# A change to a kernel

A Trainium2 kernel in raw Bass. Each change is traced through the code before it is run; then its result is given, and at the end why.

## The inputs

From the reference program:

~~~python
D_MODEL = 1024
BATCH = 1
SEQ = 512
DEPTH = 2
CHUNK = 64
N_A_LAYERS = DEPTH // 2
N_B_LAYERS = DEPTH - N_A_LAYERS
A_HEADS = 8
A_DQK = D_MODEL // 16
A_DV = D_MODEL // 8
A_QK = A_HEADS * A_DQK
A_V = A_HEADS * A_DV
A_IN = 2 * A_QK + 2 * A_V + 2 * A_HEADS
B_HEADS = 16
B_DH = D_MODEL // B_HEADS
B_DIM = B_HEADS * B_DH
LEFT_CHUNKS = 8
BAND = (LEFT_CHUNKS + 1) * CHUNK
MAX_REL = 256
N_REL = 2 * MAX_REL + 1
D_FF = -(-8 * D_MODEL // (3 * 256)) * 256
EPS = 1e-6
NEG_INIT = -1e30
DEPTH_2 = 1
HEAD_DIM = 64
DA_HEADS = 4
DA_QK = DA_HEADS * 2 * HEAD_DIM
DA_V = DA_HEADS * 2 * HEAD_DIM
NA_HEADS = 8
NA_W = NA_HEADS * HEAD_DIM
GRID_W = 64
NA_ROWS = 8
NA_COLS = 16
Q_BLOCK = 128
D_FF_2 = int(math.ceil(8 * D_MODEL / 3 / 256) * 256)
IN_COLS = 2 * DA_QK + DA_V + 3 * NA_W + 2 * D_MODEL
NEG = -1e30
_drawn_inputs = setup_inputs
def setup_inputs(seed=0):
    out = dict(first_inputs(seed))
    for name, value in second_inputs(seed + 1).items():
        if name != "x":
            out[name + "_2"] = value
    return out
def setup_inputs(seed=0):
    import zlib
    import numpy as np
    out = dict(_drawn_inputs(seed))
    spreads = {}
    factors = {'b_rel_bias': 3.807,
     'kv_norm_g': 3.245,
     'lambda_q1_2': 8.0,
     'subln_w_2': 3.631,
     'rpb_2': 4.007,
     'post_mix_w_2': 3.373,
     'pre_ffn_w_2': 3.435,
     'post_ffn_w_2': 4.84}
    for name, (base, spread) in spreads.items():
        noise = np.random.default_rng([zlib.crc32(name.encode()), seed]).standard_normal(out[name].shape)
        drawn = base * np.exp(spread * noise) if base else spread * noise
        out[name] = __import__('jax').numpy.asarray(drawn.astype(out[name].dtype))
    for name, factor in factors.items():
        out[name] = (out[name] * factor).astype(out[name].dtype)
    return out
~~~

## The kernel

This version passes the check below. Parts that the changes do not touch are left out, as marked.

~~~python
import math
from contextlib import ExitStack
import concourse.bass as bass
from concourse import mybir
F32 = mybir.dt.float32
F32R = mybir.dt.float32r
ACT = mybir.ActivationFunctionType
ALU = mybir.AluOpType
P = 128
S = 512
D = 1024
DT = D // P
# ... lines 13 to 28 left out
SLOT = 8 * 256
(MIX0, FFN0, KVN, MIX1, FFN1, FINAL, PREMIX, POSTMIX, PREFFN, POSTFFN) = (8 * i for i in range(10))
GHEAD, BGATE2, SUBLN, NGAIN = 80, 88, 104, 105
FINPRE = NGAIN
EXT = 640
RPW = 127
NRO = 14
class Stage:
    def __init__(self, name, kind, blocks, kt=DT):
        self.name, self.kind, self.blocks, self.kt = name, kind, blocks, kt
def plan():
    st = {}
    def add(name, kind, blocks, kt=DT, squares=False):
        st[name] = Stage(name, kind, blocks, kt)
        st[name].squares = squares
# ... lines 44 to 66 left out
        for half, kt in enumerate(HALVES):
# ... lines 68 to 73 left out
        x.b0, x.h0, x.r0, x.s0 = b, h, r, s
# ... lines 75 to 86 left out
        self.blocks = [(st[n], i) for n in names for i in range(st[n].blocks)]
# ... lines 88 to 104 left out
        last = self.first + len(self.blocks)
# ... lines 106 to 118 left out
def build(nc, x, a_w_in, a_b_gate, a_g_head, a_w_out, b_w_q, b_rel_bias, b_w_o, kv_norm_g, w_kv,
# ... lines 120 to 122 left out
    st = plan()
    blocks = [s for s in st.values() for _ in range(s.blocks)]
# ... lines 125 to 127 left out
    with ExitStack() as ctx:
        def sem(name):
            return ctx.enter_context(nc.semaphore(name))
# ... lines 131 to 133 left out
        ones = sb("ones", [P, P])
        gains = sb("gains", [P, NGAIN + DT])
        ss = sb("ss", [P, S])
        rs = sb("rs", [P, S])
# ... lines 138 to 143 left out
        eps = sb("eps", [P, 2])
        stage = sb("stage", [P, 2, SLOT])
        wh = sb("wh", [P, 2, SLOT], F32R)
        wl = sb("wl", [P, 2, SLOT], F32R)
        res = sb("res", [P, DT, S])
        xh = sb("xh", [P, DT, S], F32R)
        xl = sb("xl", [P, DT, S], F32R)
# ... lines 151 to 153 left out
        def at(name, kb, shape, dt=F32):
            return nc.alloc_sbuf_tensor_at(name, shape, dt, offset=region_base + int(kb * KB))
        work = at("work", 64, [P, 4, S])
# ... lines 157 to 160 left out
        x2h = at("x2h", 72, [P, DT, S], F32R)
        x2l = at("x2l", 88, [P, DT, S], F32R)
# ... lines 163 to 212 left out
        yaw = at("yaw", 96, [P, 4, S])
        ybh = at("ybh", 24, [P, 4, S], F32R)
        ybl = at("ybl", 32, [P, 4, S], F32R)
        za = at("za", 0, [P, DT, S])
# ... lines 217 to 222 stand in the diff
        w_loaded = [sem("w_loaded0"), sem("w_loaded1")]
        w_hi, w_lo = sem("w_hi"), sem("w_lo")
        mm_done = sem("mm_done")
        block_out = sem("block_out")
        n_hi, n_lo = sem("n_hi"), sem("n_lo")
        norm_sum = sem("norm_sum")
        norm_root, norm_rs, ss_zero = sem("norm_root"), sem("norm_rs"), sem("ss_zero")
        sq_src, tile_sq, ss_added = sem("sq_src"), sem("tile_sq"), sem("ss_added")
        tile_sq2, ss2_added, fin_step, fin_root, fin_res = (
            sem(n) for n in ("tile_sq2", "ss2_added", "fin_step", "fin_root", "fin_res"))
        rst_t, rst_ready, h_in = sem("rst_t"), sem("rst_ready"), sem("h_in")
        h_sig, h_act, h_full, h_hi, h_lo = sem("h_sig"), sem("h_act"), sem("h_full"), sem("h_hi"), sem("h_lo")
        m_in, m_sig, m_a, m_sum, m_hi, m_lo = (sem(n) for n in ("m_in", "m_sig", "m_a", "m_sum", "m_hi", "m_lo"))
        x_in, small_in, gate_in = sem("x_in"), sem("small_in"), sem("gate_in")
        tab_in, tab_step, tab_out = sem("tab_in"), sem("tab_step"), sem("tab_out")
        relb_in, relb_ready = [sem("relb_in0"), sem("relb_in1")], sem("relb_ready")
        q_hi, q_lo = sem("q_hi"), sem("q_lo")
        rpt_in, rpt_ready = [sem("rpt_in0"), sem("rpt_in1")], sem("rpt_ready")
        const = sem("const")
        gain_t, gain_out, gain_ready = sem("gain_t"), sem("gain_out"), sem("gain_ready")
        xt_done, xt_out = sem("xt_done"), sem("xt_out")
        wg_hi, wg_lo, g_done, g_step, g_act = sem("wg_hi"), sem("wg_lo"), sem("g_done"), sem("g_step"), sem("g_act")
        gf_in, u_t, u_ready = sem("gf_in"), sem("u_t"), sem("u_ready")
        lam_step, lam_exp, lam_mm = sem("lam_step"), sem("lam_exp"), sem("lam_mm")
        o_step, o_ready = sem("o_step"), sem("o_ready")
        a_gm, a_s, a_d, a_mask, a_p = (sem(n) for n in ("a_gm", "a_s", "a_d", "a_mask", "a_p"))
        a_pv, a_abs, a_max, a_r, a_hs, a_sq, a_ss, a_ln, a_t, a_f, a_y, a_yt, a_hi, a_lo = (
            sem(n) for n in ("a_pv", "a_abs", "a_max", "a_r", "a_hs", "a_sq", "a_ss", "a_ln", "a_t", "a_f",
                             "a_y", "a_yt", "a_hi", "a_lo"))
        s_done, s_biased, s_exp, s_inv, s_prob = (sem(n) for n in ("s_done", "s_biased", "s_exp", "s_inv", "s_prob"))
# ... lines 253 to 267 stand in the diff
            if n - start > 1:
                with eng.Fori(start, n) as j:
                    step(j, 0)
                    step(j, 1)
# ... lines 272 to 276 left out
        def _(sp):
            def sources(name, i):
# ... lines 279 to 287 left out
                if s.kind == "down":
                    f, half = int(name[4]), int(name[5])
# ... lines 290 to 323 left out
            def load_neighbour_bias(p):
# ... lines 325 to 328 left out
                for a in range(2):
                    for half in range(2):
                        src = bass.AP(rp_dram.tensor, (15 * (2 * p + a) + 1 - half) * RPW,
                                      [[1, GRID_W], [RPW, NRO], [1, GRID_W]])
                        sp.dma_start(rpt[64 * half:64 * half + 64, p % 2, a], src).then_inc(rpt_in[p % 2], 16)
            def load_pair_bias(p):
# ... lines 335 to 338 left out
                src = bass.AP(ext_dram.tensor, 2 * p * EXT, [[1, P], [EXT, 2], [1, S]])
# ... lines 340 to 458 left out
        def _(act):
            def split(pair, b, par, n, merges=0):
                act.wait_ge(w_loaded[par], (pair + 1) * 32 + merges * 16)
                if not isinstance(b, int) or b >= 2:
                    act.wait_ge(mm_done, b - 1)
                nc.scalar.copy(wh[:, par, 0:n], stage[:, par, 0:n]).then_inc(w_hi, 1)
            def part_hi(which, t, src):
                n, hi, lo, gain = SPLIT[which]
                nc.scalar.activation(hi[:, bass.ds(t, 1), :], src, ACT.Identity,
                                     scale=gains[:, bass.ds(t + gain, 1)]).then_inc(n_hi, 1)
            def outputs(name, b, i, par):
                two = st[name].kind != "down"
                act.wait_ge(block_out, b + 1)
                for a in range(2 if two else 1):
                    t = 2 * i + a if two else i
                    buf = 2 * par + a if two else par
                    tile = {"C_out": mixed, "down21": acc}.get(name, res)[:, bass.ds(t, 1), :]
# ... lines 476 to 480 left out
                    if name == "down01":
                        nc.scalar.activation(x2h[:, bass.ds(t, 1), :], tile, ACT.Identity,
                                             scale=gains[:, bass.ds(t + MIX1, 1)]).then_inc(q_hi, 1)
                    nc.scalar.activation(work[:, buf:buf + 1, :], tile, ACT.Square).then_inc(tile_sq, 1)
                    if name == "down21":
                        nc.scalar.activation(post[:, bass.ds(t, 1), :], tile, ACT.Identity,
                                             scale=gains[:, bass.ds(t + POSTFFN, 1)]).then_inc(post_ready, 1)
                    if name == "down11":
                        nc.scalar.activation(work[:, 2 + par:3 + par, :], tile, ACT.Square,
                                             scale=gains[:, bass.ds(t + FINAL, 1)]).then_inc(tile_sq2, 1)
            def epilogue(name, b, i, par):
                s = st[name]
                if s.kind == "up":
                    t = s.h0 + i
                    act.wait_ge(h_in, t + 1)
                    nc.scalar.activation(work[:, 1, :], work[:, 0, :], ACT.Sigmoid).then_inc(h_sig, 1)
                    act.wait_ge(h_full, t + 1)
                    nc.scalar.copy(hidh[:, bass.ds(i, 1), :], work[:, 2 + par:3 + par, :]).then_inc(h_hi, 1)
                elif s.squares:
                    outputs(name, b, i, par)
            def merge_epilogue(j, par):
                act.wait_ge(m_in, j + 1)
                nc.scalar.activation(work[:, 2 * par, :], work[:, 2 * par, :], ACT.Sigmoid,
                                     bias=gains[:, bass.ds(j + BGATE2 + DT, 1)]).then_inc(m_sig, 1)
                nc.scalar.activation(za[:, bass.ds(j, 1), :], za[:, bass.ds(j, 1), :], ACT.Sigmoid,
                                     bias=gains[:, bass.ds(j + BGATE2, 1)]).then_inc(m_sig, 1)
                act.wait_ge(m_sum, j + 1)
                nc.scalar.copy(mgh[:, bass.ds(j, 1), :], work[:, 2 * par + 1:2 * par + 2, :]).then_inc(m_hi, 1)
            def merges_before(s, j):
# ... lines 510 to 516 stand in the diff
                    split(s.b0 // 2 + j + par, b + 1, 1 - par, weights_of(s), merges_before(s, j + par))
                    if norm and isinstance(j, int) and j == par == 0:
                        norm()
                    finish(j, par)
                def finish(j, par):
                    if s.kind == "merge":
                        merge_epilogue(2 * j + par, par)
# ... lines 524 to 530 stand in the diff
                step(last, 0)
                if s.next:
                    split(s.next.b0 // 2, s.next.b0, 0, weights_of(s.next), merges_before(s.next, 0))
                finish(last, 1)
            def split_of(b):
                s = blocks[b]
                split(b // 2, b, b % 2, weights_of(s), merges_before(s, (b - s.b0) // 2))
            def gate_logarithm(b):
                c = int(blocks[b].name[3])
                z = og[:, 2 * c:2 * c + 2].rearrange("p h t n -> p (h t n)")
                tmp = otmp[:, :, :].rearrange("p t n -> p (t n)")
                act.wait_ge(block_out, b + 1)
# ... lines 543 to 546 left out
                nc.scalar.activation(tmp, tmp, ACT.Exp, scale=-1.0).then_inc(o_step, 1)
                act.wait_ge(o_step, 3 * c + 2)
                nc.scalar.activation(tmp, tmp, ACT.Ln, bias=1.0).then_inc(o_step, 1)
            def attention_a():
# ... lines 551 to 573 left out
                for s in range(len(A_RATE)):
                    p, j = divmod(s, A_PHASES)
                    if j == 0 and p >= 1:
# ... lines 577 to 582 left out
                        for i in range(2 * TT):
                            nc.scalar.activation(hq[:, i, :], og[:, 2 * p - 2 + i // TT, i % TT, :], ACT.Exp,
                                                 bias=hss[:, i:i + 1]).then_inc(a_f, 1)
                    if j == 0 and p < A_PAIRS:
                        if p >= 1:
                            act.wait_ge(a_pv, p)
                        for t in range(TT):
                            for a in range(2):
                                e = 2 * p + a
                                act.wait_ge(a_gm, e + 1)
                                nc.scalar.activation(pt[:, a, t, 0:S - t * P], psum[:, 6 + a, t * P:S], ACT.Exp,
                                                     bias=ut[:, t, e:e + 1], scale=-1.0).then_inc(a_d, 1)
                    if j == 1 and p >= 1:
                        for a in range(2):
                            e = 2 * p - 2 + a
                            act.wait_ge(a_yt, e + 1)
                            nc.scalar.activation(ygh[:, e, :], psum[:, 4 + a, :], ACT.Identity,
                                                 scale=gains[:, GHEAD + e:GHEAD + e + 1]).then_inc(a_hi, 1)
# ... lines 601 to 613 left out
            def attention_b():
# ... lines 615 to 622 left out
                for s in range(B_STEPS + 2):
# ... lines 624 to 632 left out
                    if 0 <= u < B_STEPS:
# ... lines 634 to 637 left out
                        for a in range(2):
                            act.wait_ge(t_done, 2 * u + a + 1)
                            nc.scalar.copy(bpt[:, a, 0:n, qt * P:(qt + 1) * P],
                                           psum[:, 6, 0:n * P].rearrange("p (k q) -> p k q", q=P)).then_inc(t_out, 1)
                    if s % TT == 1 and s > TT:
                        p = s // TT - 1
                        act.wait_ge(pv_done, p + 1)
                        nc.scalar.copy(yh[:, p, :], psum[:, 7, :]).then_inc(y_hi, 1)
                    for b in b_stream.splits(s):
                        split_of(b)
                linear("B_outB")
            def root(k):
                act.wait_ge(norm_sum, k + 1)
# ... lines 651 to 659 stand in the diff
                        t, a = divmod(i, 2)
                        act.wait_ge(rt_done, i + 1)
                        nc.scalar.copy(result[:, t, 512 * a:512 * a + 512], psum[:, 4 + i % 2, :]).then_inc(rt_out, 1)
# ... lines 663 to 668 stand in the diff
            def attention_c():
                first = st["C_qa0"].b0
                split_of(first + 1)
                root(4)
                act.wait_ge(fin_step, 2)
                nc.scalar.activation(work[:, 0, :], work[:, 0, :], ACT.Sqrt, bias=eps[:, 0:1]).then_inc(fin_root, 1)
# ... lines 675 to 680 left out
                for s in range(C_STEPS + 2):
# ... lines 682 to 688 left out
                    n, part = divmod(s, TT)
# ... lines 690 to 726 left out
            for t in range(DT):
                if t >= 2:
                    act.wait_ge(xt_done, t + 1)
                    nc.scalar.copy(res[:, t, :], psum[:, 4 + t % 2, :]).then_inc(xt_out, 1)
# ... lines 731 to 733 left out
                part_hi("x", t, res[:, t:t + 1, :])
                if t >= 4:
                    act.wait_ge(ss_added, t - 3)
                nc.scalar.activation(work[:, t % 4, :], res[:, t, :], ACT.Square).then_inc(tile_sq, 1)
            split(0, 0, 0, SLOT)
            act.wait_ge(const, 6)
            attention_a()
            feed_forward(0)
            attention_b()
# ... lines 743 to 758 stand in the diff
        def _(dve):
            vec = nc.vector
            def split(b, par, n):
                dve.wait_ge(w_hi, b + 1)
                vec.tensor_tensor(wl[:, par, 0:n], stage[:, par, 0:n], wh[:, par, 0:n].bitcast(F32),
# ... lines 764 to 770 stand in the diff
            def part_lo(which, t, src):
                n, hi, lo, gain = SPLIT[which]
                dve.wait_ge(n_hi, t + DT * n + 1)
                vec.scalar_tensor_tensor(out=lo[:, bass.ds(t, 1), :], in0=src, scalar=gains[:, bass.ds(t + gain, 1)],
                                         in1=hi[:, bass.ds(t, 1), :].bitcast(F32),
                                         op0=ALU.mult, op1=ALU.subtract).then_inc(n_lo, 1)
            def outputs(name, i, par, two):
                for a in range(2 if two else 1):
# ... lines 779 to 781 left out
                    if name == "down01":
                        dve.wait_ge(q_hi, t + 1)
                        vec.scalar_tensor_tensor(out=x2l[:, bass.ds(t, 1), :], in0=res[:, bass.ds(t, 1), :],
                                                 scalar=gains[:, bass.ds(t + MIX1, 1)],
                                                 in1=x2h[:, bass.ds(t, 1), :].bitcast(F32),
                                                 op0=ALU.mult, op1=ALU.subtract).then_inc(q_lo, 1)
# ... lines 788 to 792 left out
            def epilogue(name, b, i, par):
# ... lines 794 to 845 left out
                elif s.kind == "down":
                    f, half = int(name[4]), int(name[5])
# ... lines 848 to 850 left out
                    if f == 2 and half == 0:
                        vec.tensor_copy(r, ps[:, 0:1, :]).then_inc(block_out, 1)
                    else:
                        vec.tensor_tensor(r, r, ps[:, 0:1, :], ALU.add).then_inc(block_out, 1)
                    if half == 1:
                        outputs(name, i, par, False)
            def merge_epilogue(b, j, par):
                z, total = work[:, 2 * par, :], work[:, 2 * par + 1, :]
                a = za[:, bass.ds(j, 1), :]
                dve.wait_ge(mm_done, b + 1)
                vec.tensor_tensor(z, psum[:, 4 * par, :], rs[:, :], ALU.mult).then_inc(m_in, 1)
                dve.wait_ge(m_sig, 2 * (j + 1))
                vec.tensor_tensor(a, a, psum[:, 4 * par + 1:4 * par + 2, :], ALU.mult).then_inc(m_a, 1)
                vec.tensor_tensor(z, z, psum[:, 4 * par + 2, :], ALU.mult).then_inc(block_out, 1)
                dve.wait_ge(m_a, j + 1)
                dve.wait_ge(block_out, b + 1)
                vec.tensor_tensor(total.unsqueeze(1), a, z.unsqueeze(1), ALU.add).then_inc(m_sum, 1)
# ... lines 868 to 874 stand in the diff
                    if norm and isinstance(j, int) and j == par == 0:
                        norm()
                    finish(j, par)
                def finish(j, par):
                    b = s.b0 + 2 * j + par
                    if s.kind == "merge":
                        merge_epilogue(b, 2 * j + par, par)
# ... lines 882 to 888 stand in the diff
                step(last, 0)
                if s.next:
                    split(s.next.b0, 0, weights_of(s.next))
                finish(last, 1)
            def split_of(b):
                split(b, b % 2, weights_of(blocks[b]))
            def epilogue_of(b):
                s = blocks[b]
                epilogue(s.name, b, b - s.b0, b % 2)
            def gate_finish(b):
# ... lines 899 to 901 left out
                vec.scalar_tensor_tensor(out=z, in0=z, scalar=0.0, in1=otmp[:, :, :].rearrange("p t n -> p (t n)"),
                                         op0=ALU.min, op1=ALU.subtract).then_inc(o_ready, 1)
# ... lines 904 to 989 left out
            def attention_b():
# ... lines 991 to 996 left out
                for s in range(B_STEPS + 3):
# ... lines 998 to 1019 left out
                    if s < B_STEPS:
                        g = 2 * s
                        dve.wait_ge(s_exp, g + 2)
                        vec.reciprocal(rowinv[:, g:g + 2], rowsum[:, g:g + 2]).then_inc(s_inv, 1)
                        dve.wait_ge(s_inv, s + 1)
                        for a in range(2):
                            row = work[:, (g + a) % 4, 0:n]
                            vec.tensor_scalar(row, row, rowinv[:, g + a:g + a + 1], None, ALU.mult).then_inc(s_prob, 1)
                linear("B_outB")
            def norm_scale(k):
                dve.wait_ge(norm_root, k + 1)
                vec.reciprocal(rs[:, :], rs[:, :]).then_inc(norm_rs, 1)
                if k != 4:
# ... lines 1033 to 1039 stand in the diff
                    vec.memset(ss2[:, :], 0.0).then_inc(ss2_added, 1)
                linear(f"down{f}1")
            def both_norms(between):
                norm_scale(4)
                w = work[:, 0, :]
                vec.tensor_tensor(w, psum[:, 5, :], rs[:, :], ALU.mult).then_inc(fin_step, 1)
                dve.wait_ge(fin_step, 1)
                vec.tensor_tensor(w, w, rs[:, :], ALU.mult).then_inc(fin_step, 1)
                vec.tensor_copy(ss2[:, :], rs[:, :]).then_inc(fin_step, 1)
                between()
                dve.wait_ge(fin_root, 1)
                vec.reciprocal(w, w).then_inc(fin_step, 1)
                dve.wait_ge(fin_step, 4)
                vec.tensor_tensor(rs[:, :], rs[:, :], w, ALU.mult).then_inc(fin_step, 1)
# ... lines 1054 to 1058 left out
            def attention_c():
# ... lines 1060 to 1070 left out
                for s in range(C_STEPS + 3):
                    n, qt = divmod(s, TT)
                    head = n - 1
                    if s < C_STEPS:
# ... lines 1075 to 1078 left out
                        for a in range(2):
                            g = C_SCORE0 + 2 * s + a
                            row, scores = work[:, g % 4, :], psum[:, 4 + a, :]
                            if s < DA_STEPS:
                                bias = absd[:, 384 - qt * P:384 - qt * P + S]
                                turned = c_turns(s - 1)
                            else:
                                bias = rpt[:, n % 2, a, 6 - 2 * qt:14 - 2 * qt, ::-1]
# ... lines 1087 to 1162 left out
            for t in range(DT):
                part_lo("x", t, res[:, t:t + 1, :])
                add_square(0, t, t % 4)
            dve.wait_ge(lam_mm, 1)
            vec.tensor_copy(lam[:, 5:6], psum[:, 6, 0:1]).then_inc(lam_step, 1)
            split(0, 0, SLOT)
            attention_a()
            feed_forward(0)
# ... lines 1171 to 1193 stand in the diff
                t, a = divmod(i, 2)
                dve.wait_ge(ot_done, i + 1)
                r = result[:, t, 512 * a:512 * a + 512]
                vec.scalar_tensor_tensor(out=r, in0=psum[:, (5 + i) % 8, :], scalar=rst[:, t, 0:1], in1=r,
                                         op0=ALU.mult, op1=ALU.add).then_inc(ot_out, 1)
        @block.tensor
        def _(pe):
            mm = nc.tensor.matmul
            def three(out, a_hi, a_lo, b_hi, b_lo, start, stop):
                mm(out, a_hi, b_lo, start=start, stop=False)
# ... lines 1204 to 1209 stand in the diff
                    return h_lo, st["up" + name[4:]].h0
                return {"A_q0": (n_lo, 0), "A_outB": (a_lo, 6), "B_k0": (n_lo, DT * 2), "B_q0": (q_lo, 0), "B_outB": (y_lo, 6),
                        "C_qa0": (n_lo, DT * 4), "C_out": (m_lo, 0)}[name]
            def inputs(name):
                if name == "A_outA":
                    return ygh, ygl
                if name == "A_outB":
                    return ygh[:, 6:8], ygl[:, 6:8]
                if name[:2] in ("up", "B_"):
# ... lines 1219 to 1225 left out
            def multiply(name, b, par, first):
                s = st[name]
                pe.wait_ge(w_lo, b + 1)
                if not isinstance(b, int) or b >= 2:
                    pe.wait_ge(block_out, b - 1)
                if first:
                    sem_, count = ready(name)
                inh, inl = inputs(name)
                kt = s.kt
                whp, wlp = wh[:, par], wl[:, par]
                if s.kind in ("tokens", "gate"):
                    for t in range(TT):
                        o = psum[:, 2 * par + t // 2, 256 * (t % 2):256 * (t % 2) + 256]
                        for k in range(kt):
                            if first and t == 0:
                                pe.wait_ge(sem_, count + k + 1)
                            last = three(o, inh[:, k, t * P:(t + 1) * P], inl[:, k, t * P:(t + 1) * P],
                                         whp[:, k * 256:(k + 1) * 256], wlp[:, k * 256:(k + 1) * 256],
                                         k == 0, k == kt - 1)
                elif s.kind == "down":
                    for k in range(kt):
                        if first:
                            pe.wait_ge(sem_, count + k + 1)
                        last = three(psum[:, 2 * par, :], whp[:, k * P:(k + 1) * P], wlp[:, k * P:(k + 1) * P],
                                     inh[:, k, :], inl[:, k, :], k == 0, k == kt - 1)
                else:
                    order = [(a, k) for k in range(kt) for a in range(2)] if first else [
                        (a, k) for a in range(2) for k in range(kt)]
                    for a, k in order:
                        if first and a == 0:
                            pe.wait_ge(sem_, count + k + 1)
                        c = (a * DT + k) * P if s.kind == "up" else k * 256 + a * P
                        last = three(psum[:, 2 * par + a, :], whp[:, c:c + P], wlp[:, c:c + P],
                                     inh[:, k, :], inl[:, k, :], k == 0, k == kt - 1)
                last.then_inc(mm_done, 1)
            def unit(s, i, u):
# ... lines 1262 to 1267 left out
                whp, wlp = wh[:, par], wl[:, par]
# ... lines 1269 to 1469 left out
            def linear(name, norm=None):
                s = st[name]
                multiply(name, s.b0, 0, True)
                if norm is not None:
                    norm_total(norm)
                multiply(name, s.b0 + 1, 1, False)
                if s.blocks == 4:
                    multiply(name, s.b0 + 2, 0, False)
                    multiply(name, s.b0 + 3, 1, False)
                elif s.blocks > 4:
                    with nc.tensor.Fori(1, s.blocks // 2) as j:
                        multiply(name, s.b0 + 2 * j, 0, False)
                        multiply(name, s.b0 + 2 * j + 1, 1, False)
            def norm_total(k):
                pe.wait_ge(ss_added, 8 * (k + 1))
                if k == 4:
# ... lines 1486 to 1491 stand in the diff
                    last = nc.tensor.transpose(psum[:, bank, k * P:(k + 1) * P],
# ... lines 1493 to 1499 stand in the diff
                        if i >= 2:
                            pe.wait_ge(rt_out, i - 1)
                        turn(res, i, 4 + i % 2).then_inc(rt_done, 1)
                linear(f"up{f}1")
                linear(f"down{f}1")
# ... lines 1505 to 1526 left out
            mm(psum[:, 6, 0:1], ones[0:1, :], lam[0:1, 4:5], start=True, stop=True).then_inc(lam_mm, 1)
            pe.wait_ge(wg_lo, 1)
            for k in range(DT):
                pe.wait_ge(n_lo, k + 1)
                last = three(psum[0:16, 7, :], wgh[:, k, :], wgl[:, k, :], xh[:, k, :], xl[:, k, :],
                             k == 0, k == DT - 1)
            last.then_inc(g_done, 1)
            attention_a()
            feed_forward(0)
# ... lines 1536 to 1552 stand in the diff
        "b_gate_2", "lambda_q1_2", "lambda_k1_2", "lambda_q2_2", "lambda_k2_2", "subln_w_2", "rpb_2",
        "w_branch_a_2", "w_branch_b_2", "w_out_2", "post_mix_w_2", "pre_ffn_w_2", "w_gate_2", "w_up_2", "w_down_2",
        "post_ffn_w_2"]
def kernel(**inputs):
    import concourse.bacc as _bacc
# ... lines 1558 to 1569 left out
~~~

## The check

Each version is built for the chip and then run in the instruction-level simulator with its race detector on. The run must end, and the outputs must be finite and agree with the reference within bounds. A version can fail by a data race, a semaphore race, a deadlock, NaN or inf, wrong values, a read of memory that it has not written, or a refusal by the build. The simulator fills memory that was never written with NaN and refuses most reads of bytes that still belong to an earlier tile.

## Change 1, to the kernel above

~~~diff
--- before.py
+++ after.py
@@ -217,6 +217,10 @@
         mgh = at("mgh", 48, [P, DT, S], F32R)
         mgl = at("mgl", 0, [P, DT, S], F32R)
         mixed = at("mixed", 88, [P, DT, S])
+        wxh = at("wxh", 16, [P, 2, SLOT], F32R)
+        wxl = at("wxl", 32, [P, 2, SLOT], F32R)
+        rsm = at("rsm", 72, [P, S])
+        ssx = at("ssx", 74, [P, S])
         psum = ctx.enter_context(nc.psum_tensor("psum", [P, 8, S], F32))
         ext_dram = nc.dram_tensor("ext_scratch", [B_HEADS, EXT], F32, kind="Internal").ap()
         rp_dram = nc.dram_tensor("rp_scratch", [NA_HEADS * 15, RPW], F32, kind="Internal").ap()
@@ -253,15 +257,22 @@
         t_done, t_out, pv_done, y_hi, y_lo = (sem(n) for n in ("t_done", "t_out", "pv_done", "y_hi", "y_lo"))
         d_sq, d_ss, d_ln, d_rs, d_full, absd_ready, absd_scaled = (
             sem(n) for n in ("d_sq", "d_ss", "d_ln", "d_rs", "d_full", "absd_ready", "absd_scaled"))
-        post_scaled, rt_done, rt_out, post_ready, tok_rs, ot_done, ot_out, stored = (
-            sem(n) for n in ("post_scaled", "rt_done", "rt_out", "post_ready", "tok_rs", "ot_done", "ot_out", "stored"))
-        EVENT = {"x": 0, "A_outB": 1, "down01": 2, "B_outB": 3, "down11": 4, "C_out": 5, "post_mix": 6, "down21": 7}
+        cs_done, cs_sq, cs_add, pm_sum, pm_root, pm_rs = (
+            sem(n) for n in ("cs_done", "cs_sq", "cs_add", "pm_sum", "pm_root", "pm_rs"))
+        xp_scaled, xp_res, xp_hi, xp_lo, xp_sq, xp_add, xp_zero, xp_sum, xp_root, xp_rs = (
+            sem(n) for n in ("xp_scaled", "xp_res", "xp_hi", "xp_lo", "xp_sq", "xp_add", "xp_zero", "xp_sum",
+                             "xp_root", "xp_rs"))
+        rt_done, rt_out, post_ready, tok_rs, ot_done, ot_out, stored = (
+            sem(n) for n in ("rt_done", "rt_out", "post_ready", "tok_rs", "ot_done", "ot_out", "stored"))
+        EVENT = {"x": 0, "A_outB": 1, "down01": 2, "B_outB": 3, "down11": 4, "down21": 5}
         SPLIT = {"x": (0, xh, xl, MIX0), "A_outB": (1, x2h, x2l, FFN0), "down01": (2, xh, xl, KVN),
-                 "B_outB": (3, x2h, x2l, FFN1), "down11": (4, xh, xl, FINPRE), "post_mix": (5, xh, xl, PREFFN)}
+                 "B_outB": (3, x2h, x2l, FFN1), "down11": (4, xh, xl, FINPRE)}
         a_stream = Stream(st, a_names, A_RATE)
         b_stream = Stream(st, ["B_v0", "B_k1", "B_q1", "B_v1", "B_k2", "B_q2", "B_v2", "B_k3", "B_q3", "B_v3",
                                "B_outA"], B_RATE)
         c_stream = Stream(st, c_names, C_RATE)
+        HALF = [slice(0, S // 2), slice(S // 2, S)]
+        cout, up20 = st["C_out"].b0, st["up20"].b0
         block = ctx.enter_context(nc.Block())
         def run_pairs(eng, stage_, step, start):
             n = stage_.blocks // 2 - 1
@@ -510,7 +521,7 @@
                 if s.kind == "merge":
                     return j + 1
                 return st["C_merge"].blocks // 2 if s.b0 > st["C_merge"].b0 else 0
-            def linear(name, norm=None):
+            def linear(name, norm=None, begun=False):
                 s = st[name]
                 def step(j, par):
                     b = s.b0 + 2 * j + par
@@ -524,7 +535,9 @@
                     else:
                         epilogue(name, s.b0 + 2 * j + par, 2 * j + par, par)
                 last = s.blocks // 2 - 1
-                if last:
+                if begun:
+                    finish(0, 1)
+                elif last:
                     step(0, 0)
                     step(0, 1)
                 run_pairs(nc.scalar, s, step, 1)
@@ -651,9 +664,11 @@
                 nc.scalar.activation(rs[:, :], psum[:, 4, :], ACT.Sqrt, bias=eps[:, 0:1]).then_inc(norm_root, 1)
             def feed_forward(f):
                 def norm():
-                    root((1, 3, 6)[f])
+                    root((1, 3)[f])
                     nc.scalar.preload_act_table(ACT.Sigmoid)
-                linear(f"up{f}0", norm)
+                if f == 2:
+                    mixer_out()
+                linear(f"up{f}0", norm, f == 2)
                 linear(f"down{f}0")
                 if f == 2:
                     for i in range(2 * TT):
@@ -663,6 +678,72 @@
                 linear(f"up{f}1")
                 nc.scalar.preload_act_table(ACT.Sqrt)
                 linear(f"down{f}1")
+            def mixer_out():
+                merges = merges_before(st["C_out"], 0)
+                def halves(h):
+                    if h < 4:
+                        act.wait_ge(cs_done, h + 1)
+                    else:
+                        act.wait_ge(mm_done, cout + h - 3)
+                    for a in range(2):
+                        t, q = 2 * (h % 4) + a, 2 * h + a
+                        half = HALF[h // 4]
+                        src = psum[:, 2 * (h % 2) + a, 0:S // 2]
+                        last = nc.scalar.activation(mixed[:, t, half], src, ACT.Identity,
+                                                    scale=gains[:, POSTMIX + t:POSTMIX + t + 1])
+                        if h == 7 and a == 1:
+                            last.then_inc(block_out, 4)
+                        if q >= 4:
+                            act.wait_ge(cs_add, q - 3)
+                        nc.scalar.activation(work[:, q % 4, 0:S // 2], src, ACT.Square).then_inc(cs_sq, 1)
+                def mixer_root(h):
+                    act.wait_ge(pm_sum, h + 1)
+                    nc.scalar.activation(rsm[:, HALF[h]], psum[:, 4 + h, HALF[h]], ACT.Sqrt, bias=eps[:, 0:1]
+                                         ).then_inc(pm_root, 1)
+                def ffn_root(h):
+                    act.wait_ge(xp_sum, h + 1)
+                    nc.scalar.activation(rs[:, HALF[h]], psum[:, 6 + h, HALF[h]], ACT.Sqrt, bias=eps[:, 0:1]
+                                         ).then_inc(xp_root, 1)
+                def tiles(h, t0, t1):
+                    for t in range(t0, t1):
+                        y = 8 * h + t
+                        act.wait_ge(xp_res, y + 1)
+                        nc.scalar.activation(xh[:, t, HALF[h]], res[:, t, HALF[h]], ACT.Identity,
+                                             scale=gains[:, PREFFN + t:PREFFN + t + 1]).then_inc(xp_hi, 1)
+                        if y >= 4:
+                            act.wait_ge(xp_add, y - 3)
+                        nc.scalar.activation(work[:, t % 4, S // 2:S], res[:, t, HALF[h]], ACT.Square).then_inc(xp_sq, 1)
+                def split_late(b):
+                    act.wait_ge(w_loaded[b % 2], ((cout + b) // 2 + 1) * 32 + merges * 16)
+                    act.wait_ge(mm_done, cout)
+                    nc.scalar.copy(wxh[:, b % 2, 0:SLOT], stage[:, b % 2, 0:SLOT]).then_inc(w_hi, 1)
+                def split_ahead(b):
+                    act.wait_ge(w_loaded[b % 2], ((up20 + b) // 2 + 1) * 32 + merges * 16)
+                    act.wait_ge(mm_done, cout + b + 1)
+                    nc.scalar.copy(wh[:, b % 2, 0:SLOT], stage[:, b % 2, 0:SLOT]).then_inc(w_hi, 1)
+                split(cout // 2, cout + 1, 1, SLOT, merges)
+                split_late(2)
+                halves(0)
+                split_late(3)
+                for h in range(1, 4):
+                    halves(h)
+                mixer_root(0)
+                halves(4)
+                tiles(0, 0, 2)
+                split_ahead(0)
+                halves(5)
+                tiles(0, 2, 5)
+                split_ahead(1)
+                halves(6)
+                tiles(0, 5, 8)
+                halves(7)
+                mixer_root(1)
+                ffn_root(0)
+                tiles(1, 0, 8)
+                ffn_root(1)
+                nc.scalar.preload_act_table(ACT.Sigmoid)
+                split(up20 // 2 + 1, up20 + 2, 0, SLOT, merges)
+                epilogue("up20", up20, 0, 0)
             def rows_of_rs(n):
                 act.wait_ge(rst_t, n + 1)
                 nc.scalar.copy(rst[:, :, :], psum[:, 6, 0:TT * 8].rearrange("p (t h) -> p t h", t=TT)).then_inc(rst_ready, 1)
@@ -743,16 +824,8 @@
             feed_forward(1)
             attention_c()
             nc.scalar.preload_act_table(ACT.Sqrt)
-            linear("C_out")
-            root(5)
-            for t in range(DT):
-                act.wait_ge(sq_src, t + 1)
-                part_hi("post_mix", t, res[:, t:t + 1, :])
-            for t in range(DT):
-                act.wait_ge(ss_added, 8 * EVENT["post_mix"] + t - 3)
-                nc.scalar.activation(work[:, t % 4, :], res[:, t, :], ACT.Square).then_inc(tile_sq, 1)
             feed_forward(2)
-            act.wait_ge(norm_sum, 8)
+            act.wait_ge(norm_sum, 6)
             nc.scalar.activation(rst[:, :, :], psum[:, 4, 0:TT * 8].rearrange("p (t h) -> p t h", t=TT), ACT.Sqrt,
                                  bias=eps[:, 0:1]).then_inc(norm_root, 1)
         @block.vector
@@ -764,7 +837,7 @@
                                   ALU.subtract).then_inc(w_lo, 1)
             def add_square(event, t, buf):
                 dve.wait_ge(tile_sq, t + 8 * event + 1)
-                dve.wait_ge(ss_zero, event + 1)
+                dve.wait_ge(ss_zero, event + (2 if event == 5 else 1))
                 if not isinstance(t, int) or 8 * event + t:
                     dve.wait_ge(ss_added, t + 8 * event)
                 vec.tensor_tensor(ss[:, :], ss[:, :], work[:, buf, :], ALU.add).then_inc(ss_added, 1)
@@ -868,7 +941,86 @@
                 dve.wait_ge(m_hi, j + 1)
                 vec.tensor_tensor(mgl[:, bass.ds(j, 1), :], total.unsqueeze(1),
                                   mgh[:, bass.ds(j, 1), :].bitcast(F32), ALU.subtract).then_inc(m_lo, 1)
-            def linear(name, norm=None):
+            def mixer_out():
+                def split_late(b):
+                    dve.wait_ge(w_hi, cout + b + 1)
+                    vec.tensor_tensor(wxl[:, b % 2, 0:SLOT], stage[:, b % 2, 0:SLOT], wxh[:, b % 2, 0:SLOT].bitcast(F32),
+                                      ALU.subtract).then_inc(w_lo, 1)
+                def halves(h):
+                    part = ss[:, HALF[h // 4]]
+                    for q in (2 * h, 2 * h + 1):
+                        dve.wait_ge(cs_sq, q + 1)
+                        if q:
+                            dve.wait_ge(cs_add, q)
+                        else:
+                            dve.wait_ge(ss_zero, 6)
+                        vec.tensor_tensor(part, part, work[:, q % 4, 0:S // 2], ALU.add).then_inc(cs_add, 1)
+                def mixer_rs(h):
+                    dve.wait_ge(pm_root, h + 1)
+                    vec.reciprocal(rsm[:, HALF[h]], rsm[:, HALF[h]]).then_inc(pm_rs, 1)
+                    dve.wait_ge(pm_rs, h + 1)
+                def ffn_rs(h):
+                    dve.wait_ge(xp_root, h + 1)
+                    vec.reciprocal(rs[:, HALF[h]], rs[:, HALF[h]]).then_inc(xp_rs, 1)
+                def scale(h, t):
+                    m = mixed[:, t, HALF[h]]
+                    vec.tensor_tensor(m, m, rsm[:, HALF[h]], ALU.mult).then_inc(xp_scaled, 1)
+                def add(h, t):
+                    r = res[:, t, HALF[h]]
+                    dve.wait_ge(xp_scaled, 8 * h + t + 1)
+                    vec.tensor_tensor(r, r, mixed[:, t, HALF[h]], ALU.add).then_inc(xp_res, 1)
+                def low(h, t):
+                    dve.wait_ge(xp_hi, 8 * h + t + 1)
+                    vec.scalar_tensor_tensor(out=xl[:, t, HALF[h]], in0=res[:, t, HALF[h]],
+                                             scalar=gains[:, PREFFN + t:PREFFN + t + 1],
+                                             in1=xh[:, t, HALF[h]].bitcast(F32), op0=ALU.mult, op1=ALU.subtract
+                                             ).then_inc(xp_lo, 1)
+                def add_square_of(h, t):
+                    y, part = 8 * h + t, ssx[:, HALF[h]]
+                    dve.wait_ge(xp_sq, y + 1)
+                    if y:
+                        dve.wait_ge(xp_add, y)
+                    else:
+                        dve.wait_ge(xp_zero, 1)
+                    vec.tensor_tensor(part, part, work[:, t % 4, S // 2:S], ALU.add).then_inc(xp_add, 1)
+                def tiles(h, t0, t1):
+                    for t in range(t0, t1):
+                        if t < DT:
+                            scale(h, t)
+                        if 1 <= t <= DT:
+                            add(h, t - 1)
+                        if t >= 2:
+                            low(h, t - 2)
+                            add_square_of(h, t - 2)
+                split(cout + 1, 1, SLOT)
+                split_late(2)
+                halves(0)
+                split_late(3)
+                vec.memset(ssx[:, :], 0.0).then_inc(xp_zero, 1)
+                for h in range(1, 4):
+                    halves(h)
+                dve.wait_ge(fin_res, DT)
+                mixer_rs(0)
+                tiles(0, 0, 2)
+                halves(4)
+                tiles(0, 2, 4)
+                split(up20, 0, SLOT)
+                halves(5)
+                tiles(0, 4, 7)
+                split(up20 + 1, 1, SLOT)
+                halves(6)
+                tiles(0, 7, 10)
+                halves(7)
+                mixer_rs(1)
+                tiles(1, 0, 2)
+                ffn_rs(0)
+                tiles(1, 2, 10)
+                vec.memset(ss[:, :], 0.0).then_inc(ss_zero, 1)
+                ffn_rs(1)
+                split(up20 + 2, 0, SLOT)
+                dve.wait_ge(xp_rs, 2)
+                epilogue("up20", up20, 0, 0)
+            def linear(name, norm=None, begun=False):
                 s = st[name]
                 def step(j, par):
                     split(s.b0 + 2 * j + par + 1, 1 - par, weights_of(s))
@@ -882,7 +1034,9 @@
                     else:
                         epilogue(name, b, 2 * j + par, par)
                 last = s.blocks // 2 - 1
-                if last:
+                if begun:
+                    finish(0, 1)
+                elif last:
                     step(0, 0)
                     step(0, 1)
                 run_pairs(vec, s, step, 1)
@@ -1033,7 +1187,9 @@
                     vec.memset(ss[:, :], 0.0).then_inc(ss_zero, 1)
                 dve.wait_ge(norm_rs, k + 1)
             def feed_forward(f):
-                linear(f"up{f}0", lambda: norm_scale((1, 3, 6)[f]))
+                if f == 2:
+                    mixer_out()
+                linear(f"up{f}0", lambda: norm_scale((1, 3)[f]), f == 2)
                 linear(f"down{f}0")
                 linear(f"up{f}1")
                 if f == 1:
@@ -1171,23 +1327,8 @@
             attention_b()
             feed_forward(1)
             attention_c()
-            linear("C_out")
-            norm_scale(5)
-            dve.wait_ge(fin_res, DT)
-            for t in range(DT + 1):
-                if t >= 1:
-                    dve.wait_ge(post_scaled, t)
-                    vec.tensor_tensor(res[:, t - 1, :], res[:, t - 1, :], mixed[:, t - 1, :], ALU.add).then_inc(sq_src, 1)
-                if t < DT:
-                    vec.scalar_tensor_tensor(out=mixed[:, t, :], in0=mixed[:, t, :],
-                                             scalar=gains[:, POSTMIX + t:POSTMIX + t + 1],
-                                             in1=rs[:, :], op0=ALU.mult, op1=ALU.mult).then_inc(post_scaled, 1)
-                if t >= 1:
-                    part_lo("post_mix", t - 1, res[:, t - 1:t, :])
-            for t in range(DT):
-                add_square(6, t, t % 4)
             feed_forward(2)
-            dve.wait_ge(norm_root, 8)
+            dve.wait_ge(norm_root, 6)
             vec.reciprocal(rst[:, :, :], rst[:, :, :]).then_inc(tok_rs, 1)
             dve.wait_ge(tok_rs, 1)
             for i in range(2 * TT):
@@ -1204,6 +1345,8 @@
                 mm(out, a_lo, b_hi, start=False, stop=False)
                 return mm(out, a_hi, b_hi, start=False, stop=stop)
             def ready(name):
+                if name[:3] == "up2":
+                    return xp_lo, 8
                 if name[:2] == "up":
                     return n_lo, DT * {"0": 1, "1": 3, "2": 5}[name[2]]
                 if name[:4] == "down":
@@ -1486,6 +1629,66 @@
                     pe.wait_ge(ss2_added, DT + 1)
                     mm(psum[:, 5, :], ones[:, :], ss2[:, :], start=True, stop=True)
                 mm(psum[:, 4, :], ones[:, :], ss[:, :], start=True, stop=True).then_inc(norm_sum, 1)
+            def mixer_out():
+                def half_product(h, a, ks=range(DT)):
+                    b, half = h % 4, HALF[h // 4]
+                    whp, wlp = (wh[:, b], wl[:, b]) if b < 2 else (wxh[:, b - 2], wxl[:, b - 2])
+                    for k in ks:
+                        if h == 0 and a == 0:
+                            pe.wait_ge(m_lo, k + 1)
+                        c = k * 256 + a * P
+                        last = three(psum[:, 2 * (h % 2) + a, 0:S // 2], whp[:, c:c + P], wlp[:, c:c + P],
+                                     mgh[:, k, half], mgl[:, k, half], k == 0, k == DT - 1)
+                    return last
+                def half_up(b, h, a, ks=range(DT)):
+                    for k in ks:
+                        if b == 0 and (h == 1 or a == 0):
+                            pe.wait_ge(xp_lo, 8 * h + k + 1)
+                        c = (a * DT + k) * P
+                        last = three(psum[:, 2 * b + a, HALF[h]], wh[:, b, c:c + P], wl[:, b, c:c + P],
+                                     xh[:, k, HALF[h]], xl[:, k, HALF[h]], k == 0, k == DT - 1)
+                    return last
+                for h in range(8):
+                    if h < 4:
+                        pe.wait_ge(w_lo, cout + h + 1)
+                    if h < 2:
+                        pe.wait_ge(block_out, cout + h - 1)
+                    else:
+                        pe.wait_ge(cs_sq, 2 * h - 2)
+                    if h == 0:
+                        for k in range(DT):
+                            for a in range(2):
+                                last = half_product(h, a, (k,))
+                    else:
+                        half_product(h, 0)
+                        if h == 4:
+                            pe.wait_ge(cs_add, 8)
+                            mm(psum[:, 4, HALF[0]], ones[:, :], ss[:, HALF[0]], start=True, stop=True).then_inc(pm_sum, 1)
+                        last = half_product(h, 1)
+                    last.then_inc(cs_done if h < 4 else mm_done, 1)
+                for b in range(2):
+                    pe.wait_ge(w_lo, up20 + b + 1)
+                    pe.wait_ge(cs_sq, 14 + 2 * b)
+                    half_up(b, 0, 0)
+                    if b == 0:
+                        pe.wait_ge(cs_add, 16)
+                        mm(psum[:, 5, HALF[1]], ones[:, :], ss[:, HALF[1]], start=True, stop=True).then_inc(pm_sum, 1)
+                    else:
+                        pe.wait_ge(xp_add, 8)
+                        mm(psum[:, 6, HALF[0]], ones[:, :], ssx[:, HALF[0]], start=True, stop=True).then_inc(xp_sum, 1)
+                    half_up(b, 0, 1)
+                for k in range(DT):
+                    for a in range(2):
+                        last = half_up(0, 1, a, (k,))
+                last.then_inc(mm_done, 1)
+                half_up(1, 1, 0, range(2))
+                pe.wait_ge(xp_add, 16)
+                mm(psum[:, 7, HALF[1]], ones[:, :], ssx[:, HALF[1]], start=True, stop=True).then_inc(xp_sum, 1)
+                half_up(1, 1, 0, range(2, DT))
+                half_up(1, 1, 1).then_inc(mm_done, 1)
+                with nc.tensor.Fori(1, st["up20"].blocks // 2) as j:
+                    multiply("up20", up20 + 2 * j, 0, False)
+                    multiply("up20", up20 + 2 * j + 1, 1, False)
             def turn(tensor, i, bank):
                 t, a = divmod(i, 2)
                 for k in range(4):
@@ -1493,7 +1696,10 @@
                                                tensor[:, 4 * a + k, t * P:(t + 1) * P], ident[:, :])
                 return last
             def feed_forward(f):
-                linear(f"up{f}0", (1, 3, 6)[f])
+                if f < 2:
+                    linear(f"up{f}0", (1, 3)[f])
+                else:
+                    mixer_out()
                 linear(f"down{f}0")
                 if f == 2:
                     for i in range(2 * TT):
@@ -1536,17 +1742,15 @@
             attention_b()
             feed_forward(1)
             attention_c()
-            linear("C_out")
-            norm_total(5)
             feed_forward(2)
-            pe.wait_ge(ss_added, 8 * 8)
+            pe.wait_ge(ss_added, 8 * 6)
             for t in range(TT):
                 last = mm(psum[:, 4, t * 8:(t + 1) * 8], ss[:, t * P:(t + 1) * P], ones[:, 0:8], start=True, stop=True)
             last.then_inc(norm_sum, 1)
             pe.wait_ge(post_ready, DT)
             for i in range(2 * TT):
                 if i == 2 * TT - 1:
-                    pe.wait_ge(norm_root, 8)
+                    pe.wait_ge(norm_root, 6)
                 turn(post, i, (5 + i) % 8).then_inc(ot_done, 1)
 _INS = ["x", "a_w_in", "a_b_gate", "a_g_head", "a_w_out", "b_w_q", "b_rel_bias", "b_w_o", "kv_norm_g", "w_kv",
         "norm_mix_g", "norm_ffn_g", "ffn_w_gate", "ffn_w_up", "ffn_w_down", "final_norm_g", "pre_mix_w_2", "w_in_2",
~~~

### Trace

1. Hunks, in order.
 - Buffers: `wxh` 16–32 KB, `wxl` 32–48, `rsm` 72–74, `ssx` 74–76.
 - Semaphores: cs_*, pm_* and xp_* added, `post_scaled` dropped; EVENT and SPLIT renumbered; HALF, `cout`, `up20` added.
 - ACT: `linear(begun)`, roots (1, 3), `mixer_out`; old C_out and post-mix code removed; norm_sum 8→6.
 - DVE: `add_square` zero count, `mixer_out`, `linear(begun)`; old post-mix removed; norm_root 8→6.
 - PE: `ready` for up2, `mixer_out` on banks 0–7; final counts 6.

2. Do the new buffers overwrite live data? `mgl` is 0–16, `mgh` 48–64, `work` 64–72, `mixed` 88–104, so new names miss all of these. `wxh`/`wxl` cover `ybh` (24–32) and `ybl` (32–40), merge operands. `split_late` has `act.wait_ge(mm_done, cout)`: all merge matmuls are finished. `rsm`/`ssx` lie in `x2h`; the memset of `ssx` follows DVE's wait on w_hi cout+4, which ACT raises after that same mm_done wait. `mixed` covers `yaw` and `x2l`, and is first written after cs_done 1, hence after PE's m_lo 8. Tenants in the omitted allocation lines cannot be listed.

3. Weight slots. Block numbering: C_out has 4 blocks, so up20 = cout+4. Blocks cout, cout+1 sit in wh[0], wh[1]; cout+2, cout+3 in wxh. PE picks `(wh[:, b], wl[:, b]) if b < 2 else (wxh[:, b - 2], ...)`; split_late(2) writes index 0 and split_late(3) index 1. These agree. w_hi order on ACT is cout+1, +2, +3, up20, up20+1, up20+2; DVE takes the same order. `split_ahead(0)` overwrites wh[0] after mm_done cout+1, raised at h=4, the second and last use of block 0; split_ahead(1) after cout+2, h=5. Load thresholds: b=3 gives (cout+3)//2+1 = cout//2+2 pairs, right for an odd slot.

4. PSUM in the product halves. Half h uses banks 2(h%2), +1, columns 0:256. h=0 waits block_out cout-1, h=1 cout: merge par 0 used banks 0–2 and is drained. h=2 waits cs_sq 2, both squares of half 0; h=7 waits cs_sq 12, half 5. Identity reads precede Square on ACT's strict FIFO, so both reads are finished. The mid-h=4 total goes to bank 4, a merge bank whose DVE reads are finished by m_lo 8.

5. PSUM in the up halves. b=0 waits cs_sq 14 (half 6, banks 0–1), b=1 waits 16 (half 7, banks 2–3). Does the HALF[1] start flag damage HALF[0]? The Trainium skill's PSUM page says `first_mm` clears the bank's bits, not its data; the HALF[0] group is already complete and receives no more matmuls, so its values stay. Totals go to banks 5, 6, 7, and readers use 4+h and 6+h: matching banks, half by half.

6. Deadlock walk.
 - PE h=4 needs cs_add 8; DVE halves(3) needs cs_sq 8, ACT halves(3) needs cs_done 4, already given.
 - ACT mixer_root(0) gets pm_sum 1. DVE scales 0, 1 and adds 0, then halves(4) waits cs_sq 10; ACT does halves(4) before tiles.
 - ACT tiles(0,0,2) needs xp_res 2; DVE t=2 adds tile 1 before `low(0,0)`. Its xp_hi 1 is already reachable.
 - ACT tiles(0,2,5) needs xp_res 5; DVE tiles(0,4,7) reaches 6, and its lows 2–4 need xp_hi 5. It interleaves tile by tile.
 - DVE split(up20+1) awaits split_ahead(1), after those tiles. Then halves(6), cs_sq 14, is ahead of ACT tiles(0,5,8).
 - DVE tiles(0,7,10) produces xp_res 8 and xp_lo 8; ACT halves(7) waits cs_add 12, given by halves(5).

7. Tail: PE half_up(0,0,0) needs xp_lo 8, then cs_add 16 from DVE halves(7), giving pm_sum 2. ACT mixer_root(1) then ffn_root(0), xp_sum 1, which PE issues after half_up(1,0,0), needing only earlier values. DVE mixer_rs(1), tiles(1,0,2), ffn_rs(0): each set. ACT y=15 waits xp_add 12; DVE reaches 16; PE issues the last total; ffn_root(1) and ffn_rs(1) follow. ACT's split of up20+2 waits mm_done up20+1, raised before PE waits xp_add 16. No cycle.

8. Same-engine hazards on DVE. `add` waits xp_scaled; `low` waits xp_hi, which follows xp_res; each accumulation waits the previous cs_add or xp_add; rsm reads follow `dve.wait_ge(pm_rs, h + 1)`; rs is read after xp_rs 2. Scratch: q=4 reuses work[0] after cs_add 1; y=8 reuses it after xp_add 5; the two users own disjoint column halves. ACT's xh write is read by DVE after xp_hi and by PE after xp_lo.

9. `ss` and counts. ss_zero stood at 6 for C_out's old event 5, as `halves` still asks; the new memset makes 7, which `event + 2` demands at event 5. That memset follows mixer_rs(1), hence the PE read of `ss`. ss_added is 40 after down11, 48 after down21, equal to 8*6. norm_sum and norm_root: five roots (k=0–4), then 6. n_lo loses post_mix, while up20 and up21 use xp_lo up to 16. Removed waits: fin_res DT stays before the first add; sq_src and post_scaled have replacements in xp_*.

10. block_out now gets `last.then_inc(block_out, 4)` from ACT. Can it meet a wait early? Earlier waits stop at cout, before cs_done 1; the next is up20+1, needing DVE's up20 epilogue too. DVE reaches that after cs_sq 16, which ACT posts after the +4. Ordered. The Trainium skill lists compute semaphores as incrementing by 1, a residual doubt about +4; its wording also appears as a rule for DMA versus compute steps, and the printed lines do not show a refusal.

11. Hand-over. Old order was split b1, epilogue 0, split b2, epilogue 1. The new code splits up20+2, runs epilogue 0, then `finish(0, 1)` and pairs from 1; PE continues at j=1 with block_out up20+1. Same sequence.

12. Values: mixed = gain·raw·rsm, squares from raw PSUM, residual added, PREFFN split and squares of the new res; both halves of rs are filled. The formula is unchanged.

13. No fault follows. The riskiest access is the overwrite of wh[0] by up20's weights, closed by `act.wait_ge(mm_done, cout + b + 1)`; remaining doubt lies in omitted allocations and the +4 increment. The forecast is a pass.

Verdict before the run: it passes the check (chance of passing: 79 in 100).

### Result

The version passed the check. It also gave the right result on a Trainium2 chip.

## Why change 1 passed

A near version deadlocked:

~~~text
DeadlockException: Deadlock detected!
simulate(): machine quiescent with 53 timeline(s) still parked — deadlock:
  core 0 I-13492: parked on SemWait { wait: SyncWait { sync_type: semaphore, id: 107, ant_name: Some("n_lo"), wait_mode: sem_ge_imm, wait_value: Some(41), wait_reg: None }, receive_overhead_ns: 29 }
  core 0 I-13511: p
~~~

From that version to this one:

~~~diff
--- before.py
+++ after.py
@@ -1346,4 +1346,6 @@
                 return mm(out, a_hi, b_hi, start=False, stop=stop)
             def ready(name):
+                if name[:3] == "up2":
+                    return xp_lo, 8
                 if name[:2] == "up":
                     return n_lo, DT * {"0": 1, "1": 3, "2": 5}[name[2]]
~~~

The fragile place is `up21`'s first multiply. `linear` calls `multiply(name, s.b0, 0, True)`, which takes `sem_, count = ready(name)` and waits for `count + k + 1`.

The change removes the `part_lo("post_mix", ...)` calls, and SPLIT keeps events 0 to 4. With eight tiles each, `n_lo` therefore ends at 40. The old lookup `n_lo, DT * {"0": 1, "1": 3, "2": 5}[name[2]]` gives 40 for `up21`, so k = 0 would ask for 41. The near version's message shows exactly that: I-13492 parked on `n_lo`, `wait_value: Some(41)`. The message names no engine; it is likely PE at `up21`, since `feed_forward(2)` now runs `mixer_out()` in place of `linear` for `up20`.

The lines `if name[:3] == "up2": return xp_lo, 8` turn these waits into 9 to 16. DVE's `low` posts `xp_lo` once per tile and half, first half then second, 16 in all. Value 8 + k + 1 thus covers both halves of tile k, as all 16 increments come from the one vector queue in that order.

The rule comes from the code and the message: a wait above the total that all the increments add can never be met.

The trace in hindsight. Step 9 decided it: "n_lo loses post_mix, while up20 and up21 use xp_lo up to 16". It did not work out 40 against 41. Step 1 is false in "EVENT and SPLIT renumbered" as to SPLIT: that table only loses `post_mix`, and its entries 0 to 4 keep their numbers.

Step 10 is false in "Earlier waits stop at cout, before cs_done 1": PE's wait for `cout` is at h = 1, after the product that posts `cs_done` 1. The late `block_out` increment is still safe.

Step 11 is false in "Same sequence": DVE's `split(up20 + 2, 0, SLOT)` now precedes `epilogue("up20", up20, 0, 0)`, whereas by the step's own account the old order put epilogue 0 before split b2.

The result settles step 10's doubt about an increment of 4. Step 2 left the unlisted tenants open, step 3's four blocks and step 9's `ss_zero` 6 rest on left-out lines; the passing run and chip result show no fault there.

To carry over. When a change removes a stage that posts a shared counting semaphore, recount its final total against every remaining wait, including those reached through a lookup such as `ready` by a later block like `up21`.
